# A change to a kernel

A Trainium2 kernel in Tile for eight cores. Each change is traced through the code before it is run; then its result is given, and at the end why.

## The reference

~~~python
import math
import jax, jax.numpy as jnp
from jax import lax
import numpy as np
D_MODEL = 1024
BATCH = 1
SEQ = 1024
DEPTH = 1
D_MIX = D_MODEL
D_SSM = D_MIX // 2
SSM_GROUP = 16
N_SSM_GROUPS = D_SSM // SSM_GROUP
SSM_STATE = 64
N_DIR = 2
D_FOURIER = D_MIX - D_SSM
N_FOURIER_HEADS = 4
FOURIER_HEAD_DIM = D_FOURIER // N_FOURIER_HEADS
D_FF = 2816
CONV_WIDTH = 3
RMS_EPS = 1e-6
DT_MIN = 1e-3
DT_MAX = 1e-1
kernel_name = "hymba_style_s5_fnet_convffn_encoder"
def rmsnorm(x, g):
    xf = x.astype(jnp.float32)
    y = xf * lax.rsqrt(jnp.mean(xf * xf, axis=-1, keepdims=True) + RMS_EPS)
    return (y * g.astype(jnp.float32)).astype(x.dtype)
def _ssm_combine(left, right):
    a_l, b_l = left
    a_r, b_r = right
    return a_r * a_l, a_r * b_l + b_r
def s5_direction(uf, lam_re, lam_im, log_dt, b_re, b_im, c_re, c_im, reverse):
    f32 = jnp.float32
    lam = lax.complex(lam_re.astype(f32), lam_im.astype(f32))
    dt = jnp.exp(log_dt.astype(f32))[:, None]
    lam_bar = jnp.exp(lam * dt)
    b = lax.complex(b_re.astype(f32), b_im.astype(f32))
    b_bar = ((lam_bar - 1.0) / lam)[..., None] * b
    c = lax.complex(c_re.astype(f32), c_im.astype(f32))
    bu = jnp.einsum('gph,blgh->blgp', b_bar, uf)
    a = jnp.broadcast_to(lam_bar, (1, uf.shape[1]) + lam_bar.shape)
    _, states = lax.associative_scan(_ssm_combine, (a, bu), reverse=reverse, axis=1)
    return jnp.einsum('ghp,blgp->blgh', c, states).real
def s5_mixer(u, lam_re, lam_im, log_dt, b_re, b_im, c_re, c_im, d_skip, w_glu, b_glu):
    bsz, L, _ = u.shape
    uf = u.astype(jnp.float32)
    ug = uf.reshape(bsz, L, N_SSM_GROUPS, SSM_GROUP)
    y = (s5_direction(ug, lam_re[0], lam_im[0], log_dt[0], b_re[0], b_im[0], c_re[0], c_im[0], False)
         + s5_direction(ug, lam_re[1], lam_im[1], log_dt[1], b_re[1], b_im[1], c_re[1], c_im[1], True))
    y = (y.reshape(bsz, L, D_SSM) + d_skip.astype(jnp.float32) * uf).astype(u.dtype)
    z = jax.nn.gelu(y)
    return z * jax.nn.sigmoid(z @ w_glu + b_glu)
def fourier_mixer(v, w_fourier):
    bsz, L, _ = v.shape
    vh = v.astype(jnp.float32).reshape(bsz, L, N_FOURIER_HEADS, FOURIER_HEAD_DIM)
    mixed = jnp.fft.fft2(vh, axes=(1, 3), norm='ortho').real.astype(v.dtype)
    out = jnp.einsum('blhc,hcd->blhd', mixed, w_fourier)
    return out.reshape(bsz, L, D_FOURIER)
def conv_ffn(h, w_up, conv_w, conv_b, w_down):
    L = h.shape[1]
    up = h @ w_up
    half = CONV_WIDTH // 2
    padded = jnp.pad(up, ((0, 0), (half, half), (0, 0)))
    conv = conv_b
    for k in range(CONV_WIDTH):
        conv = conv + conv_w[k] * padded[:, k:k + L]
    gate, val = jnp.split(conv, 2, axis=-1)
    return (jax.nn.gelu(gate) * val) @ w_down
def setup_float32(seed: int = 0) -> dict:
    key = jax.random.key(0)
    ks = jax.random.split(key, 24)
    f32 = jnp.float32
    G, P, H = N_SSM_GROUPS, SSM_STATE, SSM_GROUP
    def nrm(k, shape, scale):
        return jax.random.normal(k, shape, f32) * scale
    x = jax.random.normal(ks[0], (BATCH, SEQ, D_MODEL), f32)
    g_mix = 1.0 + nrm(ks[1], (DEPTH, D_MODEL), 0.02)
    w_in = nrm(ks[2], (DEPTH, D_MODEL, D_MIX), D_MODEL ** -0.5)
    ssm_lam_re = -0.5 * jnp.exp(nrm(ks[3], (DEPTH, N_DIR, G, P), 0.05))
    n_idx = jnp.arange(P, dtype=f32)
    ssm_lam_im = math.pi * n_idx + nrm(ks[4], (DEPTH, N_DIR, G, P), 0.01)
    ssm_log_dt = jax.random.uniform(ks[5], (DEPTH, N_DIR, G), f32,
                                    math.log(DT_MIN), math.log(DT_MAX))
    b_scale = (2.0 * H) ** -0.5
    ssm_b_re = nrm(ks[6], (DEPTH, N_DIR, G, P, H), b_scale)
    ssm_b_im = nrm(ks[7], (DEPTH, N_DIR, G, P, H), b_scale)
    c_scale = P ** -0.5
    ssm_c_re = nrm(ks[8], (DEPTH, N_DIR, G, H, P), c_scale)
    ssm_c_im = nrm(ks[9], (DEPTH, N_DIR, G, H, P), c_scale)
    ssm_d = nrm(ks[10], (DEPTH, D_SSM), 1.0)
    w_glu = nrm(ks[11], (DEPTH, D_SSM, D_SSM), D_SSM ** -0.5)
    b_glu = nrm(ks[12], (DEPTH, D_SSM), 0.02)
    w_fourier = nrm(ks[13], (DEPTH, N_FOURIER_HEADS, FOURIER_HEAD_DIM, FOURIER_HEAD_DIM),
                    FOURIER_HEAD_DIM ** -0.5)
    w_out = nrm(ks[14], (DEPTH, D_MIX, D_MODEL), D_MIX ** -0.5)
    g_ffn = 1.0 + nrm(ks[15], (DEPTH, D_MODEL), 0.02)
    w_up = nrm(ks[16], (DEPTH, D_MODEL, 2 * D_FF), D_MODEL ** -0.5)
    conv_w = nrm(ks[17], (DEPTH, CONV_WIDTH, 2 * D_FF), CONV_WIDTH ** -0.5)
    conv_b = nrm(ks[18], (DEPTH, 2 * D_FF), 0.02)
    w_down = nrm(ks[19], (DEPTH, D_FF, D_MODEL), D_FF ** -0.5)
    g_final = 1.0 + nrm(ks[20], (D_MODEL,), 0.02)
    return {
        "x": x, "g_mix": g_mix, "w_in": w_in,
        "ssm_lam_re": ssm_lam_re, "ssm_lam_im": ssm_lam_im, "ssm_log_dt": ssm_log_dt,
        "ssm_b_re": ssm_b_re, "ssm_b_im": ssm_b_im, "ssm_c_re": ssm_c_re, "ssm_c_im": ssm_c_im,
        "ssm_d": ssm_d, "w_glu": w_glu, "b_glu": b_glu, "w_fourier": w_fourier,
        "w_out": w_out, "g_ffn": g_ffn, "w_up": w_up, "conv_w": conv_w, "conv_b": conv_b,
        "w_down": w_down, "g_final": g_final,
    }
def reference_float32(x, g_mix, w_in, ssm_lam_re, ssm_lam_im, ssm_log_dt, ssm_b_re, ssm_b_im,
              ssm_c_re, ssm_c_im, ssm_d, w_glu, b_glu, w_fourier, w_out, g_ffn, w_up,
              conv_w, conv_b, w_down, g_final):
    h = x
    for i in range(DEPTH):
        xn = rmsnorm(h, g_mix[i])
        proj = xn @ w_in[i]
        u = proj[..., :D_SSM]
        v = proj[..., D_SSM:]
        y_ssm = s5_mixer(u, ssm_lam_re[i], ssm_lam_im[i], ssm_log_dt[i], ssm_b_re[i],
                         ssm_b_im[i], ssm_c_re[i], ssm_c_im[i], ssm_d[i], w_glu[i], b_glu[i])
        y_fft = fourier_mixer(v, w_fourier[i])
        h = h + jnp.concatenate([y_ssm, y_fft], axis=-1) @ w_out[i]
        h = h + conv_ffn(rmsnorm(h, g_ffn[i]), w_up[i], conv_w[i], conv_b[i], w_down[i])
    return rmsnorm(h, g_final)
_drawn_inputs = setup_float32
def setup_float32(seed=0):
    import zlib
    import numpy as np
    out = dict(_drawn_inputs(seed))
    spreads = {}
    factors = {'g_mix': 4.707,
     'ssm_lam_re': 8.0,
     'b_glu': 8.0,
     'g_ffn': 4.033,
     'conv_b': 4.046,
     'g_final': 2.95}
    for name, (base, spread) in spreads.items():
        noise = np.random.default_rng([zlib.crc32(name.encode()), seed]).standard_normal(out[name].shape)
        drawn = base * np.exp(spread * noise) if base else spread * noise
        out[name] = __import__('jax').numpy.asarray(drawn.astype(out[name].dtype))
    for name, factor in factors.items():
        out[name] = (out[name] * factor).astype(out[name].dtype)
    return out
def setup_inputs():
    return {k: jnp.asarray(v).astype(jnp.bfloat16) for k, v in setup_float32(0).items()}
def reference(**inputs):
    out = reference_float32(**{k: v.astype(jnp.float32) for k, v in inputs.items()})
    return jax.tree.map(lambda v: v.astype(jnp.bfloat16), out)
~~~

## The kernel

This version passes the check below. Parts that the changes do not touch are left out, as marked.

~~~python
import math
import ml_dtypes
import numpy as np
import concourse.bass as bass
from concourse import mybir
from concourse.libnrt import get_dma_mask_from_physical
from concourse.replica_groups import PhysicalAddress, logical_to_physical_core_id
AF = mybir.ActivationFunctionType
ALU = mybir.AluOpType
BF = mybir.dt.bfloat16
F32 = mybir.dt.float32
ALL = ("core_a", "core_b", "hbm")
GROUPS = [list(range(8))]
TWO_PI = 2.0 * math.pi
NFF = 11
NPRE = 4
NOWN = 3
EPS = 1e-6
MAGIC = 12582912.0
TURN = 2.0 * math.pi * (1 - 1e-6)
C_ID, C_CC, C_SC, C_IOTA, C_ALT = 0, 128, 256, 384, 512
C_END = 514
def input_shard_spec():
    return {
        "ssm_lam_re": (None, None, ALL, None),
        "ssm_lam_im": (None, None, ALL, None),
        "ssm_log_dt": (None, None, ALL),
        "ssm_b_re": (None, None, ALL, None, None),
        "ssm_b_im": (None, None, ALL, None, None),
        "ssm_c_re": (None, None, ALL, None, None),
        "ssm_c_im": (None, None, ALL, None, None),
        "ssm_d": (None, ALL),
        "w_fourier": (None, ("core_a", "core_b"), None, "hbm"),
    }
def _constants():
    c = np.zeros((128, C_END), np.float64)
    p = np.arange(128)
    c[:, C_ID : C_ID + 128] = np.eye(128)
    ang = 2 * np.pi * ((p[:, None] * p[None, :]) % 128) / 128
    c[:, C_CC : C_CC + 128] = np.cos(ang) / np.sqrt(128)
    c[:, C_SC : C_SC + 128] = np.sin(ang) / np.sqrt(128)
    c[:, C_IOTA : C_IOTA + 128] = p[None, :]
    c[:, C_ALT] = 1 / 32
    c[:, C_ALT + 1] = -1 / 32
    tok = 8 * p[:, None] + np.arange(8)[None, :]
    k = np.arange(512)
    ang = 2 * np.pi * ((tok[:, :, None] * k[None, None, :]) % 1024) / 1024
    cs = np.concatenate([np.cos(ang), np.sin(ang)], 2) / 32
    edge = np.zeros((2, 8, 130))
    edge[0, 1:, 0] = 1
    edge[1, :7, 129] = 1
    b = ml_dtypes.bfloat16
    return [np.ascontiguousarray(v).astype(b) for v in (c, cs, edge)]
def _route(arm, rank):
    base = arm.logical - arm.logical % 8
    dst = logical_to_physical_core_id(base + rank)
    return PhysicalAddress.from_phys(dst), get_dma_mask_from_physical(arm.pa.phys, dst)
def kernel(tc, ins, outs):
    nc = tc.nc
    V, S, G, T = nc.vector, nc.scalar, nc.gpsimd, nc.tensor
    out = outs[0]
    c_np, cs_np, ed_np = _constants()
    cst_d = nc.inline_tensor(c_np, "cst")
    cs_d = nc.inline_tensor(cs_np, "cstab")
    ed_d = nc.inline_tensor(ed_np, "edge")
    pid = nc.sync.partition_id()
    x_d = ins["x"]
    with tc.sbuf_pool(name="wp", bufs=1) as wp, tc.psum_pool(name="ps", bufs=8) as pp:
        def ps(shape, dt=F32):
            return pp.tile(shape, dt, tag="b", name="b")
        sp = wp
        def sb(shape, dt, name, pool=None):
            return (pool or sp).tile(shape, dt, name=name, tag=name)
        wup = [sb([128, 2, 1408], BF, f"wup{k}", wp) for k in range(8)]
        wout = sb([128, 8, 1024], BF, "wout", wp)
        wglu = sb([128, 4, 512], BF, "wglu", wp)
        cst = sb([128, C_END], BF, "cst_sb", wp)
        gfin = sb([128, 1024], BF, "gfin", wp)
        vec = sb([128, 96], F32, "vec", wp)
        bgh = sb([128, 4], F32, "bgh", wp)
        xown = sb([128, 1024], BF, "xown", wp)
        xh = sb([128, 1024], BF, "xh", wp)
        hsel = sb([128, 130], BF, "hsel", wp)
        zz = sb([64, 8, 130], BF, "zz", wp)
# ... lines 85 to 91 left out
        hT = sb([128, 8, 130], BF, "hT", wp)
        hg = sb([128, 8, 130], BF, "hg", wp)
        hn = sb([128, 8, 130], BF, "hn", wp)
        hp = sb([128, 8, 130], BF, "hp", wp)
        sq = sb([128, 8, 130], BF, "sq", wp)
        mhalf = sb([128, 8], F32, "mhalf", wp)
        dum = sb([128, 2], F32, "dum", wp)
        ident = cst[:, C_ID : C_ID + 128]
        with tc.sbuf_pool(name="fp", bufs=1) as fp:
            sp = fp
            xr = sb([128, 8, 1024], BF, "xr")
            xT = sb([128, 8, 8, 128], BF, "xT")
            ET = mybir.EngineType
            man = tc.manual_schedule(engines={ET.PE, ET.DVE, ET.Activation, ET.Pool, ET.SP})
            man.__enter__()
            pst = sb([128, 128], BF, "pst")
            ld4 = sb([128, 2], BF, "ld4")
            V.memset(pst[:], 0.0)
            V.memset(dum[:], 0.0)
            S.dma_start(out=ld4[64:68, :], in_=ins["ssm_log_dt"][0].rearrange("d g -> g d"))
            S.dma_start(
                out=pst[0:4, :].rearrange("g (d p) -> g d p", d=2),
                in_=ins["ssm_lam_re"][0].rearrange("d g p -> g d p"),
            )
            S.dma_start(
                out=pst[32:36, :].rearrange("g (d p) -> g d p", d=2),
                in_=ins["ssm_lam_im"][0].rearrange("d g p -> g d p"),
            )
            S.activation(dum[:, 0:1], dum[:, 1:2], AF.Exp)
            nc.sync.dma_start(out=cst[:], in_=cst_d[:, :])
            win = sb([128, 8, 192], BF, "win")
            w_in = ins["w_in"][0].rearrange("(k p) c -> p k c", p=128)
            wf = sb([128, 64], BF, "wf")
            gmx = sb([128, 8], BF, "gmx")
            G.dma_start(out=wf[:], in_=ins["w_fourier"][0, 0])
            nc.sync.dma_start(out=win[:, :, 64:192], in_=w_in[:, :, bass.ds((pid // 2) * 128 + 512, 128)])
            G.dma_start(out=gmx[:], in_=ins["g_mix"][0].rearrange("(k p) -> p k", p=128))
            bst = sb([128, 2, 4, 16], BF, "bst")
            for ri, nm in enumerate(("ssm_b_re", "ssm_b_im")):
                for d in range(2):
                    G.dma_start(
                        out=bst[64 * d : 64 * d + 64, ri],
                        in_=ins[nm][0, d].rearrange("g p h -> p g h"),
                    )
            cstg = sb([64, 2, 2, 64], BF, "cstg")
            for ri, nm in enumerate(("ssm_c_re", "ssm_c_im")):
                S.dma_start(
                    out=cstg[:, ri], in_=ins[nm][0].rearrange("d g h p -> (g h) d p")
                )
            xv = x_d[0].rearrange("(c j) d -> c j d", j=8)
            for j in range(8):
                nc.sync.dma_start(out=xr[:, j, :], in_=xv[:, j, :])
                if j == 1:
                    nc.sync.dma_start(out=win[:, :, 0:64], in_=w_in[:, :, bass.ds(pid * 64, 64)])
            dcol = sb([128, 4], BF, "dcol")
            dc1 = sb([16, 4], BF, "dc1")
            G.dma_start(out=dc1[:], in_=ins["ssm_d"][0].rearrange("(g h) -> h g", h=16))
            cs = sb([128, 8, 1024], BF, "cs")
            for h in range(2):
                nc.sync.dma_start(out=cs[:, 4 * h : 4 * h + 4], in_=cs_d[:, 4 * h : 4 * h + 4, :])
            nc.sync.dma_start(out=wglu[:], in_=ins["w_glu"][0].rearrange("(p k) c -> p k c", k=4))
            wo = ins["w_out"][0].rearrange("(h p k) c -> h p k c", h=2, k=4)
            for h in range(4):
                nc.sync.dma_start(
                    out=wout[:, 2 * h : 2 * h + 2], in_=wo[h // 2, :, 2 * (h % 2) : 2 * (h % 2) + 2]
                )
            vB = sb([128, 128], BF, "vB")
            half = pid % 2
            cw_rows = ins["conv_w"][0].rearrange("k c -> (k c)")
            cw_rows = cw_rows.rearrange("(q s t p) -> s q t p", s=2, t=11, p=128)
            cb_rows = ins["conv_b"][0].rearrange("(q s t p) -> s q t p", s=2, t=11, p=128)
            bgl = sb([128, 4], BF, "bgl")
            nc.sync.dma_start(out=bgl[:], in_=ins["b_glu"][0].rearrange("(p m) -> p m", m=4))
            nc.sync.dma_start(out=xown[:], in_=x_d[0, bass.ds(pid * 128, 128), :])
            V.memset(xh[:], 0.0)
            V.memset(hsel[:], 0.0)
            nc.sync.dma_start(out=xh[0:1, :], in_=x_d[0, bass.ds((pid * 128 + 1023) % 1024, 1), :])
            nc.sync.dma_start(out=xh[1:2, :], in_=x_d[0, bass.ds((pid * 128 + 128) % 1024, 1), :])
            nc.sync.dma_start(out=hsel[0:2, :].unsqueeze(1), in_=ed_d[:, bass.ds(pid, 1), :])
            for q in range(6):
                nc.sync.dma_start(
                    out=vB[11 * q : 11 * q + 11, :], in_=cw_rows[bass.ds(half, 1), q].rearrange("s t p -> (s t) p")
                )
            for q in range(2):
                nc.sync.dma_start(
                    out=vB[66 + 11 * q : 77 + 11 * q, :],
                    in_=cb_rows[bass.ds(half, 1), q].rearrange("s t p -> (s t) p"),
                )
            nc.sync.dma_start(out=vB[88:96, :], in_=ins["g_ffn"][0].rearrange("(t p) -> t p", p=128))
            nc.sync.dma_start(out=gfin[:], in_=ins["g_final"].rearrange("(o d) -> o d", o=1).to_broadcast([128, 1024]))
            wu = ins["w_up"][0].rearrange("(k p) (b s c) -> s k p b c", p=128, b=2, s=2)
            wd = ins["w_down"][0].rearrange("(s t p) c -> s t p c", s=2, p=128)
            def load_up(k):
                for b in range(2):
                    nc.sync.dma_start(
                        out=wup[k][:, b, :], in_=wu[bass.ds(half, 1), k, :, b, :].rearrange("s p c -> (s p) c")
                    )
            for k in range(NPRE):
                load_up(k)
            V.memset(ones[:], 1.0)
            V.memset(zz[:, 0, 0:1], 0.0)
            V.memset(zz[:, 7, 129:130], 0.0)
            V.memset(yf[:, 0, 0:1], 0.0)
            V.memset(yf[:, 7, 129:130], 0.0)
            V.memset(mhalf[:], -0.5)
            X = sb([128, 2, 4, 128], BF, "X")
            V.memset(X[0:64, :, :, 0:1], 0.0)
            V.memset(X[64:128, :, :, 127:128], 0.0)
            bpad = sb([128, 2, 4, 240], BF, "bpad")
            CW = sb([128, 2, 4, 17, 16], BF, "CW")
# ... lines 202 to 204 left out
            NQ = 9
# ... lines 206 to 211 left out
            tps, pjs = {}, {}
            def x_transpose(j):
                tps[j] = ps([128, 8, 128], BF)
                for k in range(8):
                    T.transpose(tps[j][:, k, :], xr[:, j, 128 * k : 128 * k + 128], ident)
            def x_square(j):
                S.activation(junk, xr[:, j, :], AF.Square, accum_out=ss[:, j : j + 1])
            def x_evict(j):
                V.tensor_copy(xT[:, j], tps[j][:])
            def rstd(h):
                s_ = slice(4 * h, 4 * h + 4)
                G.tensor_scalar(rinv[:, s_], ss[:, s_], 1.0 / 1024, EPS, ALU.mult, ALU.add)
                G.tensor_tensor(rinv[:, s_], rinv[:, s_], mhalf[:, 0:4], ALU.pow)
            def project(jp):
                pjs[jp] = ps([128, 2, 192])
                for jj in range(2):
                    for k in range(8):
                        T.matmul(
                            pjs[jp][:, jj, :], xT[:, 2 * jp + jj, k, :], Wc[:, k, :], start=k == 0, stop=k == 7
                        )
            def evict_u(jp):
                V.tensor_mul(
                    utok[:, :, 2 * jp : 2 * jp + 2, :].rearrange("c g j h -> c j g h"),
                    pjs[jp][:, :, 0:64].rearrange("c j (g h) -> c j g h", h=16),
                    rinv[:, 2 * jp : 2 * jp + 2].unsqueeze(2).unsqueeze(3).to_broadcast([128, 2, 4, 16]),
                )
            def evict_v(jp):
                for jj in range(2):
                    j = 2 * jp + jj
                    S.activation(pq[:, j, :], pjs[jp][:, jj, 64:192], AF.Identity, scale=rinv[:, j : j + 1])
# ... lines 242 to 288 left out
            AB = sb([128, 128], BF, "AB")
# ... lines 290 to 335 left out
            BSH = [128, 2, 4, 16]
# ... lines 337 to 348 left out
            BL = sb([128, 2, 4, 128], BF, "BL")
            m1 = sb([128, 2, 4, 144], BF, "m1")
            m2 = sb([128, 2, 4, 144], BF, "m2")
            SH = [128, 4, 8, 16]
            def bc_b(ri):
                return bb[:, ri].unsqueeze(2).to_broadcast(SH)
            def bc_p(ri):
                return pwb[:, ri].rearrange("p j g -> p g j").unsqueeze(3).to_broadcast(SH)
            def v4(m):
                return m[:, :, 0:128].rearrange("p g (j h) -> p g j h", h=16)
            G.tensor_mul(v4(m2[:, 0]), bc_b(1), bc_p(1))
# ... lines 360 to 388 left out
            BT = sb([128, 2, 4, 128], BF, "BT")
# ... lines 390 to 395 left out
            cc = sb([128, 2, 4, 16], F32, "cc")
# ... lines 397 to 405 left out
            U = sb([128, 4, 128], BF, "U")
            CO = sb([128, 2, 4, 8, 16], BF, "CO")
            SQ = [128, 4, NQ, 16]
            def bc_c(ri):
                return cc[:, ri].unsqueeze(2).to_broadcast(SQ)
            def bc_q(ri):
                return pw[:, ri].rearrange("p q g -> p g q").unsqueeze(3).to_broadcast(SQ)
            def v9(m):
                return m.rearrange("p g (j h) -> p g j h", h=16)
            G.tensor_mul(v9(m2[:, 0]), bc_c(1), bc_q(1))
# ... lines 416 to 420 left out
            E = sb([128, 2, 4, 128], BF, "E")
# ... lines 422 to 457 left out
            KM = sb([128, 4, 128], BF, "KM")
# ... lines 459 to 463 left out
            Z = sb([128, 2, 4, 128], BF, "Z")
            def scan(ri):
                V.tensor_tensor_scan(
                    Z[:, ri].rearrange("p g c -> p (g c)"),
                    rdec[:].rearrange("p g c -> p (g c)"),
                    zin[:, ri].rearrange("p g c -> p (g c)"),
                    0.0,
                    ALU.mult,
                    ALU.add,
                )
# ... lines 474 to 497 left out
            for j in range(8):
                T.matmul(op_[:], pq[:, j, 64:128], cs[:, j, 512:1024], start=j == 0, stop=j == 7)
            es = hT[0:64].rearrange("p a b -> p (a b)")[:, 0:513]
            os_ = hg[0:64].rearrange("p a b -> p (a b)")[:, 0:513]
            S.copy(es[:, 0:512], ep[:])
# ... lines 503 to 516 left out
            for g in range(4):
                T.matmul(y_ps[:, g, :], U[:, g, :], KM[:, g, :], start=True, stop=False)
                for ri in range(2):
                    T.matmul(
                        y_ps[:, g, :],
                        X[:, ri, g, :],
                        CO[:, ri, g].rearrange("p j h -> p (j h)"),
                        start=False,
                        stop=ri == 1,
                    )
            Zt = hn[:].rearrange("p a b -> p (a b)")[:, 0:512].rearrange("p (j g h) -> p j g h", j=8, g=4)
            S.activation(
                Zt.rearrange("c j g h -> c g j h"),
# ... lines 530 to 533 left out
            for j in (0, 7, 1, 2, 3, 4, 5, 6):
                T.matmul(
                    z_ps[j // 4][:, j % 4, :], Zt[:, j].rearrange("c g h -> c (g h)"), hid[:], start=True, stop=True
                )
            zo = zz[:, :, 1:129].rearrange("p r (c j) -> p r c j", j=8)
            S.copy(zz[:, 1:8, 0:1], z_ps[1][:, 3, 15:127:16].unsqueeze(2))
            S.copy(zz[:, 0:7, 129:130], z_ps[0][:, 0, 16:128:16].unsqueeze(2))
            V.tensor_copy(zo[:, :, :, 0:4], z_ps[0][:].rearrange("p j (r c) -> p r c j", c=16))
            S.copy(zo[:, :, :, 4:8], z_ps[1][:].rearrange("p j (r c) -> p r c j", c=16))
            man.__exit__(None, None, None)
            vps = ps([128, 96], BF)
            T.transpose(vps[:], vB[0:96, :], cst[0:96, C_ID : C_ID + 96])
            V.tensor_copy(vec[:], vps[:])
            S.mul(bgh[:], bgl[:], 0.5)
            with tc.collective(replica_groups=GROUPS, shared_outs=[fP[:], zP[:]], sems=2) as cc:
                for n, (dst, src) in enumerate(((fP, yf), (zP, zz))):
                    inc = cc.remote_dma_broadcast_einops(
                        dst[:], src[:], remote_sem=cc.sems[n], rearrange="R (P Q) S F -> S (R P) Q F",
                        sizes={"Q": 4},
                    )
                    cc.wait_inc(cc.sems[n], inc.ins.remote_sem_inc() if hasattr(inc, "ins") else inc, acquire=[dst[:]])
            for k in range(NPRE, 8):
                G.memset(wup[k][0:1, :, 0:1], 0.0)
                load_up(k)
        with tc.sbuf_pool(name="lp", bufs=1, reuse_waits="tile") as lp:
            wdn = []
            def load_dn(t):
                G.memset(wdn[t][0:1, 0:1], 0.0)
                nc.sync.dma_start(out=wdn[t][:], in_=wd[bass.ds(half, 1), t].rearrange("s p c -> (s p) c"))
            for t in range(NFF):
                wdn.append(sb([128, 1024], BF, f"wdn{t}", lp))
            for t in range(5):
                load_dn(t)
            gath = sb([128, 8, 1024], BF, "gath", lp)
            hb = [ps([128, 3, 130]) for _ in range(3)]
            def hps(m):
                return hb[m // 3][:, m % 3, :]
            for m in range(8):
                T.matmul(
                    hps(m), xh[:, 128 * m : 128 * m + 128], hsel[:], start=m % 3 == 0, stop=False,
                    skip_group_check=True,
                )
                T.matmul(
                    hps(m)[:, 1:129], xown[:, 128 * m : 128 * m + 128], ident, start=False, stop=False,
                    skip_group_check=True,
                )
            for k in range(4):
                for m in range(8):
                    T.matmul(
                        hps(m), wout[:, 4 + k, 128 * m : 128 * m + 128], fP[:, k, :], start=False, stop=False,
                        skip_group_check=True,
                    )
            for m in range(4):
                g_ps = ps([128, 130])
                for k in range(4):
                    T.matmul(g_ps[:], wglu[:, k, m:512:4], zP[:, k, :], start=k == 0, stop=k == 3)
                S.activation(gt[:, m, :], g_ps[:], AF.Tanh, bias=bgh[:, m : m + 1], scale=1.0)
                V.scalar_tensor_tensor(zg[:, m], gt[:, m], 1.0, zP[:, m], ALU.add, ALU.mult)
            for m in range(8):
                for k in range(4):
                    T.matmul(
                        hps(m), wout[:, k, 128 * m : 128 * m + 128], zg[:, k, :], start=False, stop=k == 3,
                        skip_group_check=True,
                    )
                S.activation(sq[:, m, :], hps(m), AF.Square)
                V.tensor_scalar_mul(hg[:, m, :], hps(m), vec[:, 88 + m : 89 + m])
            s_ps = ps([128, 2])
            rh = sb([128, 2], F32, "rh", wp)
            V.memset(rh[:], 1.0)
            for m in range(8):
                T.matmul(s_ps[:, 0:1], sq[:, m, 0:128], ones[:, 0:1], start=m == 0, stop=m == 7)
                T.matmul(
                    s_ps[0:2, 1:2], sq[:, m, 128:130], ones[:, 0:1], start=False, stop=m == 7, skip_group_check=True
                )
            V.tensor_scalar(rh[:, 0:1], s_ps[:, 0:1], 1.0 / 1024, EPS, ALU.mult, ALU.add)
            V.tensor_scalar(rh[0:2, 1:2], s_ps[0:2, 1:2], 1.0 / 1024, EPS, ALU.mult, ALU.add)
            G.tensor_tensor(rh[:], rh[:], mhalf[:, 0:2], ALU.pow)
            dgh = sb([128, 130], BF, "dgh", wp)
            V.tensor_scalar_mul(dgh[:, 0:128], ident, rh[:, 0:1])
            V.tensor_scalar_mul(dgh[0:2, 128:130], cst[0:2, C_ID : C_ID + 2], rh[0:2, 1:2])
            rb_ps = ps([128, 130])
            T.matmul(rb_ps[:, 0:128], ones[:], dgh[:, 0:128], start=True, stop=True)
            T.matmul(rb_ps[:, 128:130], ones[0:2, :], dgh[0:2, 128:130], start=True, stop=True)
            rbs = sb([128, 130], BF, "rbs", wp)
            V.tensor_copy(rbs[:], rb_ps[:])
            for q in range(4):
                V.tensor_mul(
                    hn[:, 2 * q : 2 * q + 2, :], hg[:, 2 * q : 2 * q + 2, :],
                    rbs[:].unsqueeze(1).to_broadcast([128, 2, 130]),
                )
            for m in range(8):
                S.copy(hT[:, m, :], hps(m))
            def to_peer(cc, dst, src):
                for arm in tc.SwitchCoreId([mybir.EngineType.Pool], n=128):
                    pa, mask = _route(arm, (arm.logical % 8) ^ 1)
                    cc.remote_dma(
                        dst, src, remote_sem=cc.sems[0], pid=pa.pnc, routing_id=pa.rid, dma_engine_mask=mask
                    )
                cc.wait_inc(cc.sems[0], 16, acquire=[dst])
            with tc.collective(
                replica_groups=GROUPS, shared_outs=[hp[:]], sems=1, alternate_barrier_sems=True
            ) as cc:
                to_peer(cc, hp[:], hn[:])
            op = lp
            o_ps = [ps([128, 512]) for _ in range(4)]
            for t in range(5, NFF):
                load_dn(t)
            ps_out = sb([128, 1024], BF, "ps_out", lp)
            ps_in = sb([128, 1024], BF, "ps_in", lp)
            def ffn(i, src, acc, first, last):
                u_p = ps([128, 2, 130])
                for b in range(2):
                    for k in range(8):
                        T.matmul(
                            u_p[:, b, :], wup[k][:, b, 128 * i : 128 * i + 128], src[:, k, :],
                            start=k == 0, stop=k == 7,
                        )
                cv = op.tile([128, 2, 128], F32, tag="cv", name="cv", bufs=3)
                ga = op.tile([128, 128], F32, tag="ga", name="ga", bufs=3)
                hh = op.tile([128, 128], BF, tag="hh", name="hh", bufs=3)
                for b in range(2):
                    t = i + 11 * b
                    S.activation(
                        cv[:, b, :], u_p[:, b, 1:129], AF.Identity,
                        bias=vec[:, 66 + t : 67 + t], scale=vec[:, 22 + t : 23 + t],
                    )
                    V.scalar_tensor_tensor(
                        cv[:, b, :], u_p[:, b, 0:128], vec[:, t : t + 1], cv[:, b, :], ALU.mult, ALU.add
                    )
                    V.scalar_tensor_tensor(
                        cv[:, b, :], u_p[:, b, 2:130], vec[:, 44 + t : 45 + t], cv[:, b, :], ALU.mult, ALU.add
                    )
                S.activation(ga[:], cv[:, 0, :], AF.Gelu_apprx_tanh)
                V.tensor_mul(hh[:], ga[:], cv[:, 1, :])
                for h in range(2):
                    T.matmul(
                        acc[h][:], hh[:], wdn[i][:, 512 * h : 512 * h + 512], start=first, stop=last,
                        skip_group_check=True,
                    )
            for i in range(NOWN):
                ffn(i, hn, o_ps[0:2], i == 0, False)
            for i in range(NFF):
                ffn(i, hp, o_ps[2:4], i == 0, i == NFF - 1)
            S.copy(ps_out[:, 0:512], o_ps[2][:])
            V.tensor_copy(ps_out[:, 512:1024], o_ps[3][:])
            with tc.collective(
                replica_groups=GROUPS, shared_outs=[ps_in[:]], sems=1, alternate_barrier_sems=True
            ) as cc:
                to_peer(cc, ps_in[:], ps_out[:])
            for i in range(NOWN, NFF):
                if i == NOWN:
                    for h in range(2):
                        for m in range(4):
                            T.matmul(
                                o_ps[h][:, 128 * m : 128 * m + 128], hT[:, 4 * h + m, 1:129], ident,
                                start=False, stop=False, skip_group_check=True,
                            )
                if i == NFF - 1:
                    for h in range(2):
                        T.matmul(
                            o_ps[h][:], ident, ps_in[:, 512 * h : 512 * h + 512], start=False, stop=False,
                            skip_group_check=True,
                        )
                ffn(i, hn, o_ps[0:2], False, i == NFF - 1)
            fs = op.tile([128, 2], F32, name="fs")
            jf = op.tile([128, 1024], BF, name="jf")
            og = op.tile([128, 1024], F32, name="og")
            for h in range(2):
                c = slice(512 * h, 512 * h + 512)
                S.activation(jf[:, c], o_ps[h][:], AF.Square, scale=1.0 / 32, accum_out=fs[:, h : h + 1])
                V.tensor_mul(og[:, c], o_ps[h][:], gfin[:, c])
            fr = op.tile([128, 1], F32, name="fr")
            V.scalar_tensor_tensor(fr[:], fs[:, 0:1], EPS, fs[:, 1:2], ALU.add, ALU.add)
            G.tensor_tensor(fr[:], fr[:], mhalf[:, 0:1], ALU.pow)
            of = op.tile([128, 1024], BF, name="of")
            V.tensor_scalar_mul(of[:, 0:640], og[:, 0:640], fr[:])
            S.mul(of[:, 640:1024], og[:, 640:1024], fr[:])
            with tc.collective(
                replica_groups=GROUPS, shared_outs=[gath[:]], sems=7, alternate_barrier_sems=True
            ) as cc:
                for arm in tc.SwitchCoreId([ET.Pool, ET.SP], n=128):
                    r = arm.logical % 8
                    if r:
                        pa, mask = _route(arm, 0)
                        cc.remote_dma(
                            gath[:, r, :], of[:], remote_sem=cc.sems[r - 1], pid=pa.pnc, routing_id=pa.rid,
                            dma_engine_mask=mask,
                        )
                    else:
                        cc.wait_entry_barrier(synchronizes=[gath[:]])
                        nc.sync.dma_start(out=out[0, 0:128, :], in_=of[:])
                        for q in (2, 1, 3, 4, 6, 5, 7):
                            src = logical_to_physical_core_id(arm.logical + q)
                            n = bin(get_dma_mask_from_physical(src, arm.pa.phys)).count("1")
                            cc.wait_inc(cc.sems[q - 1], n, acquire=[gath[:, q, :]])
                            nc.sync.dma_start(out=out[0, 128 * q : 128 * q + 128, :], in_=gath[:, q, :])
~~~

## The check

Each version is built for the chip and then run in the instruction-level simulator with its race detector on. The run must end, and the outputs must be finite and agree with the reference within bounds. A version can fail by a data race, a semaphore race, a deadlock, NaN or inf, wrong values, a read of memory that it has not written, or a refusal by the build. The simulator fills memory that was never written with NaN and refuses most reads of bytes that still belong to an earlier tile. Tile gives a tile its slot at its first write; tiles of one tag take their slots in the order in which the code first writes them, while other ready work may be reordered; a deadlock over slots is found when the kernel is built.

## Change 1, to the kernel above

~~~diff
--- before.py
+++ after.py
@@ -13,8 +13,9 @@
 GROUPS = [list(range(8))]
 TWO_PI = 2.0 * math.pi
 NFF = 11
-NPRE = 4
-NOWN = 3
+NPRE = 5
+NOWN = 4
+NDN = 4
 EPS = 1e-6
 MAGIC = 12582912.0
 TURN = 2.0 * math.pi * (1 - 1e-6)
@@ -147,37 +148,41 @@
             dc1 = sb([16, 4], BF, "dc1")
             G.dma_start(out=dc1[:], in_=ins["ssm_d"][0].rearrange("(g h) -> h g", h=16))
             cs = sb([128, 8, 1024], BF, "cs")
-            for h in range(2):
-                nc.sync.dma_start(out=cs[:, 4 * h : 4 * h + 4], in_=cs_d[:, 4 * h : 4 * h + 4, :])
-            nc.sync.dma_start(out=wglu[:], in_=ins["w_glu"][0].rearrange("(p k) c -> p k c", k=4))
-            wo = ins["w_out"][0].rearrange("(h p k) c -> h p k c", h=2, k=4)
-            for h in range(4):
-                nc.sync.dma_start(
-                    out=wout[:, 2 * h : 2 * h + 2], in_=wo[h // 2, :, 2 * (h % 2) : 2 * (h % 2) + 2]
-                )
             vB = sb([128, 128], BF, "vB")
             half = pid % 2
             cw_rows = ins["conv_w"][0].rearrange("k c -> (k c)")
             cw_rows = cw_rows.rearrange("(q s t p) -> s q t p", s=2, t=11, p=128)
             cb_rows = ins["conv_b"][0].rearrange("(q s t p) -> s q t p", s=2, t=11, p=128)
             bgl = sb([128, 4], BF, "bgl")
-            nc.sync.dma_start(out=bgl[:], in_=ins["b_glu"][0].rearrange("(p m) -> p m", m=4))
-            nc.sync.dma_start(out=xown[:], in_=x_d[0, bass.ds(pid * 128, 128), :])
             V.memset(xh[:], 0.0)
             V.memset(hsel[:], 0.0)
-            nc.sync.dma_start(out=xh[0:1, :], in_=x_d[0, bass.ds((pid * 128 + 1023) % 1024, 1), :])
-            nc.sync.dma_start(out=xh[1:2, :], in_=x_d[0, bass.ds((pid * 128 + 128) % 1024, 1), :])
-            nc.sync.dma_start(out=hsel[0:2, :].unsqueeze(1), in_=ed_d[:, bass.ds(pid, 1), :])
+            small = [
+                (bgl[:], ins["b_glu"][0].rearrange("(p m) -> p m", m=4)),
+                (hsel[0:2, :].unsqueeze(1), ed_d[:, bass.ds(pid, 1), :]),
+                (xh[0:1, :], x_d[0, bass.ds((pid * 128 + 1023) % 1024, 1), :]),
+                (xh[1:2, :], x_d[0, bass.ds((pid * 128 + 128) % 1024, 1), :]),
+            ]
             for q in range(6):
-                nc.sync.dma_start(
-                    out=vB[11 * q : 11 * q + 11, :], in_=cw_rows[bass.ds(half, 1), q].rearrange("s t p -> (s t) p")
-                )
+                small.append((vB[11 * q : 11 * q + 11, :], cw_rows[bass.ds(half, 1), q].rearrange("s t p -> (s t) p")))
             for q in range(2):
-                nc.sync.dma_start(
-                    out=vB[66 + 11 * q : 77 + 11 * q, :],
-                    in_=cb_rows[bass.ds(half, 1), q].rearrange("s t p -> (s t) p"),
-                )
-            nc.sync.dma_start(out=vB[88:96, :], in_=ins["g_ffn"][0].rearrange("(t p) -> t p", p=128))
+                small.append(
+                    (vB[66 + 11 * q : 77 + 11 * q, :], cb_rows[bass.ds(half, 1), q].rearrange("s t p -> (s t) p"))
+                )
+            small.append((vB[88:96, :], ins["g_ffn"][0].rearrange("(t p) -> t p", p=128)))
+            def load_small(n):
+                for _ in range(n):
+                    o, i = small.pop(0)
+                    nc.sync.dma_start(out=o, in_=i)
+            for h in range(2):
+                nc.sync.dma_start(out=cs[:, 4 * h : 4 * h + 4], in_=cs_d[:, 4 * h : 4 * h + 4, :])
+                load_small(3)
+            nc.sync.dma_start(out=wglu[:], in_=ins["w_glu"][0].rearrange("(p k) c -> p k c", k=4))
+            load_small(1)
+            wo = ins["w_out"][0].rearrange("(h p k) c -> h p k c", h=2, k=4)
+            for h in (1, 0):
+                nc.sync.dma_start(out=wout[:, 4 * h : 4 * h + 4], in_=wo[h])
+                load_small(3)
+            nc.sync.dma_start(out=xown[:], in_=x_d[0, bass.ds(pid * 128, 128), :])
             nc.sync.dma_start(out=gfin[:], in_=ins["g_final"].rearrange("(o d) -> o d", o=1).to_broadcast([128, 1024]))
             wu = ins["w_up"][0].rearrange("(k p) (b s c) -> s k p b c", p=128, b=2, s=2)
             wd = ins["w_down"][0].rearrange("(s t p) c -> s t p c", s=2, p=128)
@@ -553,18 +558,20 @@
                     )
                     cc.wait_inc(cc.sems[n], inc.ins.remote_sem_inc() if hasattr(inc, "ins") else inc, acquire=[dst[:]])
             for k in range(NPRE, 8):
-                G.memset(wup[k][0:1, :, 0:1], 0.0)
+                G.tensor_copy(wup[k][0:1, :, 0:1], zz[0:1, 0:2, 1:2])
                 load_up(k)
         with tc.sbuf_pool(name="lp", bufs=1, reuse_waits="tile") as lp:
             wdn = []
             def load_dn(t):
-                G.memset(wdn[t][0:1, 0:1], 0.0)
+                if t >= NDN:
+                    G.tensor_copy(wdn[t][0:1, 0:1], hn[0:1, 7, 0:1])
                 nc.sync.dma_start(out=wdn[t][:], in_=wd[bass.ds(half, 1), t].rearrange("s p c -> (s p) c"))
             for t in range(NFF):
                 wdn.append(sb([128, 1024], BF, f"wdn{t}", lp))
-            for t in range(5):
+            for t in range(NDN):
                 load_dn(t)
-            gath = sb([128, 8, 1024], BF, "gath", lp)
+            ga0 = sb([128, 8, 512], BF, "ga0", lp)
+            ga1 = sb([128, 8, 514], BF, "ga1", lp)
             hb = [ps([128, 3, 130]) for _ in range(3)]
             def hps(m):
                 return hb[m // 3][:, m % 3, :]
@@ -634,13 +641,15 @@
                 replica_groups=GROUPS, shared_outs=[hp[:]], sems=1, alternate_barrier_sems=True
             ) as cc:
                 to_peer(cc, hp[:], hn[:])
+            man = tc.manual_schedule(engines={ET.PE})
+            man.__enter__()
             op = lp
             o_ps = [ps([128, 512]) for _ in range(4)]
-            for t in range(5, NFF):
+            for t in range(NDN, NFF):
                 load_dn(t)
             ps_out = sb([128, 1024], BF, "ps_out", lp)
             ps_in = sb([128, 1024], BF, "ps_in", lp)
-            def ffn(i, src, acc, first, last):
+            def up(i, src, own):
                 u_p = ps([128, 2, 130])
                 for b in range(2):
                     for k in range(8):
@@ -650,7 +659,10 @@
                         )
                 cv = op.tile([128, 2, 128], F32, tag="cv", name="cv", bufs=3)
                 ga = op.tile([128, 128], F32, tag="ga", name="ga", bufs=3)
-                hh = op.tile([128, 128], BF, tag="hh", name="hh", bufs=3)
+                if own:
+                    hh = op.tile([128, 128], BF, name=f"ho{i}")
+                else:
+                    hh = op.tile([128, 128], BF, tag="hh", name="hh", bufs=4)
                 for b in range(2):
                     t = i + 11 * b
                     S.activation(
@@ -665,65 +677,85 @@
                     )
                 S.activation(ga[:], cv[:, 0, :], AF.Gelu_apprx_tanh)
                 V.tensor_mul(hh[:], ga[:], cv[:, 1, :])
+                return hh
+            def down(i, hh, o, h, first, last):
+                T.matmul(
+                    o[:], hh[:], wdn[i][:, 512 * h : 512 * h + 512], start=first, stop=last, skip_group_check=True
+                )
+            ho, hq = {}, {}
+            def down_peer(i):
                 for h in range(2):
-                    T.matmul(
-                        acc[h][:], hh[:], wdn[i][:, 512 * h : 512 * h + 512], start=first, stop=last,
-                        skip_group_check=True,
-                    )
+                    down(i, hq[i], o_ps[2 + h], h, i == 0, i == NFF - 1)
             for i in range(NOWN):
-                ffn(i, hn, o_ps[0:2], i == 0, False)
+                ho[i] = up(i, hn, True)
             for i in range(NFF):
-                ffn(i, hp, o_ps[2:4], i == 0, i == NFF - 1)
+                hq[i] = up(i, hp, False)
+                if i >= 2:
+                    down_peer(i - 2)
+            for i in range(2):
+                ho[NOWN + i] = up(NOWN + i, hn, True)
+                down_peer(NFF - 2 + i)
             S.copy(ps_out[:, 0:512], o_ps[2][:])
             V.tensor_copy(ps_out[:, 512:1024], o_ps[3][:])
+            man.__exit__(None, None, None)
             with tc.collective(
                 replica_groups=GROUPS, shared_outs=[ps_in[:]], sems=1, alternate_barrier_sems=True
             ) as cc:
                 to_peer(cc, ps_in[:], ps_out[:])
-            for i in range(NOWN, NFF):
-                if i == NOWN:
-                    for h in range(2):
-                        for m in range(4):
-                            T.matmul(
-                                o_ps[h][:, 128 * m : 128 * m + 128], hT[:, 4 * h + m, 1:129], ident,
-                                start=False, stop=False, skip_group_check=True,
-                            )
-                if i == NFF - 1:
-                    for h in range(2):
+            man = tc.manual_schedule(engines={ET.PE})
+            man.__enter__()
+            for i in range(NOWN + 2, NFF):
+                ho[i] = up(i, hn, True)
+            S.activation(dum[:, 0:1], ho[NFF - 1][:, 0:1], AF.Sqrt, scale=0.0)
+            og0 = op.tile([128, 512], BF, name="og0")
+            og1 = op.tile([128, 512], F32, name="og1")
+            fs = op.tile([128, 2], F32, name="fs")
+            jf = op.tile([128, 512], BF, name="jf")
+            for h in range(2):
+                for m in range(4):
+                    T.matmul(
+                        o_ps[h][:, 128 * m : 128 * m + 128], hT[:, 4 * h + m, 1:129], ident,
+                        start=m == 0, stop=False, skip_group_check=True,
+                    )
+                for i in range(NFF):
+                    if i == NFF - 1:
                         T.matmul(
                             o_ps[h][:], ident, ps_in[:, 512 * h : 512 * h + 512], start=False, stop=False,
                             skip_group_check=True,
                         )
-                ffn(i, hn, o_ps[0:2], False, i == NFF - 1)
-            fs = op.tile([128, 2], F32, name="fs")
-            jf = op.tile([128, 1024], BF, name="jf")
-            og = op.tile([128, 1024], F32, name="og")
-            for h in range(2):
-                c = slice(512 * h, 512 * h + 512)
-                S.activation(jf[:, c], o_ps[h][:], AF.Square, scale=1.0 / 32, accum_out=fs[:, h : h + 1])
-                V.tensor_mul(og[:, c], o_ps[h][:], gfin[:, c])
-            fr = op.tile([128, 1], F32, name="fr")
-            V.scalar_tensor_tensor(fr[:], fs[:, 0:1], EPS, fs[:, 1:2], ALU.add, ALU.add)
-            G.tensor_tensor(fr[:], fr[:], mhalf[:, 0:1], ALU.pow)
-            of = op.tile([128, 1024], BF, name="of")
-            V.tensor_scalar_mul(of[:, 0:640], og[:, 0:640], fr[:])
-            S.mul(of[:, 640:1024], og[:, 640:1024], fr[:])
+                    down(i, ho[i], o_ps[h], h, False, i == NFF - 1)
+                S.activation(jf[:], o_ps[h][:], AF.Square, scale=1.0 / 32, accum_out=fs[:, h : h + 1])
+                V.tensor_mul((og0, og1)[h][:], o_ps[h][:], gfin[:, 512 * h : 512 * h + 512])
+            ms = op.tile([128, 1], F32, name="ms")
+            of1 = op.tile([128, 514], BF, name="of1")
+            fr = of1[:, 512:514].bitcast(F32)
+            V.scalar_tensor_tensor(ms[:], fs[:, 0:1], EPS, fs[:, 1:2], ALU.add, ALU.add)
+            S.activation(ms[:], ms[:], AF.Sqrt)
+            V.reciprocal(fr, ms[:])
+            V.tensor_scalar_mul(of1[:, 0:512], og1[:], fr)
+            man.__exit__(None, None, None)
             with tc.collective(
-                replica_groups=GROUPS, shared_outs=[gath[:]], sems=7, alternate_barrier_sems=True
+                replica_groups=GROUPS, shared_outs=[ga0[:], ga1[:]], sems=7, alternate_barrier_sems=True
             ) as cc:
-                for arm in tc.SwitchCoreId([ET.Pool, ET.SP], n=128):
+                for arm in tc.SwitchCoreId([ET.Pool, ET.SP, ET.DVE], n=128):
                     r = arm.logical % 8
                     if r:
                         pa, mask = _route(arm, 0)
-                        cc.remote_dma(
-                            gath[:, r, :], of[:], remote_sem=cc.sems[r - 1], pid=pa.pnc, routing_id=pa.rid,
-                            dma_engine_mask=mask,
-                        )
+                        for dst, src in ((ga0, og0), (ga1, of1)):
+                            cc.remote_dma(
+                                dst[:, r, :], src[:], remote_sem=cc.sems[r - 1], pid=pa.pnc, routing_id=pa.rid,
+                                dma_engine_mask=mask,
+                            )
                     else:
-                        cc.wait_entry_barrier(synchronizes=[gath[:]])
-                        nc.sync.dma_start(out=out[0, 0:128, :], in_=of[:])
-                        for q in (2, 1, 3, 4, 6, 5, 7):
+                        cc.wait_entry_barrier(synchronizes=[ga0[:], ga1[:]])
+                        def finish_rows(q, a, b):
+                            rows = slice(128 * q, 128 * q + 128)
+                            nc.sync.dma_start(out=out[0, rows, 512:1024], in_=b[:, 0:512])
+                            V.tensor_scalar_mul(a, a, b[:, 512:514].bitcast(F32))
+                            nc.sync.dma_start(out=out[0, rows, 0:512], in_=a)
+                        finish_rows(0, og0[:], of1[:])
+                        for q in (1, 3, 5, 4, 7, 2, 6):
                             src = logical_to_physical_core_id(arm.logical + q)
                             n = bin(get_dma_mask_from_physical(src, arm.pa.phys)).count("1")
-                            cc.wait_inc(cc.sems[q - 1], n, acquire=[gath[:, q, :]])
-                            nc.sync.dma_start(out=out[0, 128 * q : 128 * q + 128, :], in_=gath[:, q, :])
+                            cc.wait_inc(cc.sems[q - 1], 2 * n, acquire=[ga0[:, q, :], ga1[:, q, :]])
+                            finish_rows(q, ga0[:, q, :], ga1[:, q, :])
~~~

### Trace

1. Hunks in order.
   - Constants: `NPRE` 5, `NOWN` 4, new `NDN` 4.
   - Input loads: small DMAs collected in `small` and issued by `load_small`; `wout` loaded as two halves.
   - Gates: `wup[k]` and `wdn[t]` take copies from `zz` and `hn` in place of memsets; `wdn[0..3]` take none.
   - `gath` becomes `ga0` [128,8,512] and `ga1` [128,8,514].
   - FFN: two PE `manual_schedule` sections, `ffn` split into `up` and `down`, tiles `ho{i}`, `hh` with 4 buffers, banks `o_ps[0..3]` first written in another order.
   - Tail: `og0`, `og1`, `jf`, `ms`, `of1` with `fr` as a bitcast of its last two columns; Sqrt and reciprocal replace the Pool pow.
   - Gather: two remote DMAs per sender on one semaphore, wait `2 * n`; DVE joins the switch and scales on core 0.

2. Small loads. The list holds 4 + 6 + 2 + 1 = 13 entries. `load_small` takes 3+3, then 1, then 3+3 = 13, so none is left out and no pop meets an empty list. `vB` rows 0..65, 66..87 and 88..95 are all loaded before the transpose of rows 0:96. `hsel` and `xh` still follow `V.memset(xh[:], 0.0)` and `V.memset(hsel[:], 0.0)` in code. Those memsets wait on no SP load, so the manual order of SP and DVE gains no cycle.

3. `wout`. Formerly h=2 wrote `wout[:, 4:6]` from `wo[1, :, 0:2]`, and h=3 wrote 6:8 from `wo[1, :, 2:4]`. Now `wo[1]` is [128,4,1024] into `wout[:, 4:8]`. The mapping is the same and both halves are loaded.

4. Gates. `G.tensor_copy(wup[k][0:1, :, 0:1], zz[0:1, 0:2, 1:2])` is [1,2,1] on both sides, bf16, in SBUF, on partition 0. `zz` columns 1:129 are written by `zo`. The broadcast only reads `zz`, so a second reader is harmless. For k=5..7 both halves of `wup[k]` are then loaded; k=0..4 load earlier. `wdn[t]` for t=4..10 reads `hn[0:1, 7, 0:1]`, written by the q=3 multiply before that code. For t=0..3 the DMA itself is the first write and carries the wait for the old `fp` bytes. Could a DMA land on live `fp` data? The slot is given at the first write and Tile places the waits there, as for any tile.

5. Space in `lp`. `ga0` plus `ga1` is 8192 + 8224 = 16416 bytes against 16384. The `ho` tiles add 11 × 256 = 2816. `og` 4096, `jf` 2048 and `of` 2048 become 1024 + 2048, 1024 and 1028. Growth is small and closes here.

6. Do the `ho` tiles share one slot? Each is `op.tile([128, 128], BF, name=f"ho{i}")` without a tag in a pool of `bufs=1`. All eleven stay live until the final loops. If the tag were taken from the Python variable `hh`, they would fight over the slots. The explicit name is distinct for each i, and the natural reading is that the tag defaults to that name. The printed lines do not settle it fully; it stays a small doubt.

7. Peer loop. At i=0: `hq[0]` is made. At i=2: `up(2)`, then `down_peer(0)` with start. At i=10: `down_peer(8)`. The tail loop gives `up(4)`, `down_peer(9)`, `up(5)`, `down_peer(10)` with stop. Each index 0..10 occurs once. Writing `hq[i]` with 4 slots needs `hq[i-4]` released; its matmul stands after `up(i-2)`, ahead of `up(i)` in PE order. No cycle arises. `cv` and `ga` are freed by ACT and DVE work of an earlier trip, independent of later PE work.

8. PSUM slots. The three `hb` banks are freed by the `hT` copies, which precede the section. `o_ps[2]` and `o_ps[3]` are first written at `down_peer(0)`; `o_ps[0]` and `o_ps[1]` only in the last loops. At most two accumulators plus `u_p` tiles are live in the peer phase, and up to four banks of accumulators with the peer pair released by the `ps_out` copies. Eight slots suffice with the fixed order.

9. Accumulation in `o_ps[h]`. The m=0 transpose-like matmul has `start=m == 0` and writes columns 0:128; m=1..3 have start False on the other columns. Is stale or NaN PSUM added there? The Trainium skill's PSUM page states that a `first_mm` matmul clears the bits of the whole 2 KiB bank for the quadrants written, so m=1..3 meet clear bits and overwrite. All 128 partitions are written. Eleven `down` calls and one `ps_in` matmul then add, and i=10 stops. Own i run 0..3, 4, 5, 6..10, so every `ho` exists. The value is the former sum.

10. `ps_in` order. PE needs `ps_in` only at i=10 of each h. The send needs `ps_out`, which depends on the first manual section. Neither peer's send depends on a PE reaching that point, so the exchange cannot wait on itself.

11. Tail arithmetic. `fs` holds two halves of the mean of squares; `ms` = sum + EPS, then Sqrt and reciprocal, equal to the old power. The dummy `S.activation(dum[:, 0:1], ho[NFF - 1][:, 0:1], AF.Sqrt, scale=0.0)` takes the root of 0 from a finite written tile. ScalarE and VectorE both read `o_ps[h]`; Tile serialises a pair of engines on one bank. `jf` is rewritten by the same engine under Tile's tracking.

12. Bitcast. `of1` rows have 1028 bytes and `fr` begins at byte 1024, a multiple of 4; viewed as F32 the row is 257 elements. In `ga1`, slice q starts its scalar at 1028q + 1024: 1024 at q=0, 4108 at q=3, 8220 at q=7, all multiples of 4. This keeps the SBUF page's rule that an operand starts at a multiple of its element size. Reciprocal writes `fr` before `of1[:, 0:512]` is scaled by it, through the same tile.

13. Semaphores. Core r issues `ga0[:, r, :]` from `og0` and `ga1[:, r, :]` from `of1`, each raising `cc.sems[r - 1]` by n. The single wait is `2 * n`, the full total, so no partial set can meet it. The DMA page warns of two DMAs on one semaphore where an intermediate count is awaited; here only the total is. The loop 1,3,5,4,7,2,6 covers all seven senders.

14. Core 0. `finish_rows` reads `b`, scales `a` in place on DVE, then stores it. Both halves are acquired by one wait; DVE is listed in the switch. In-place operands coincide exactly, so no partial overlap occurs. `og0` is written in place only in arms with r = 0, while arms with r nonzero send `og0`. Is that a race? One core runs one arm, so the send and the write never meet in one core. How the builder orders accesses across exclusive arms is not shown; the earlier arms already mixed waits and sends on `gath`. Columns 0:512 and 512:1024 of all 1024 rows are stored. The extra bf16 rounding of `og0` is small.

15. No fault follows from the printed lines. The riskiest new access is the DVE in-place write of `ga0[:, q, :]` after remote arrival, closed by `cc.wait_inc(cc.sems[q - 1], 2 * n, acquire=[ga0[:, q, :], ga1[:, q, :]])`. Remaining doubts are the default tag of `ho{i}` and builder handling of DVE inside the switch. The forecast is a pass.

Verdict before the run: it passes the check (chance of passing: 77 in 100).

### Result

The version produced NaN or inf.

~~~text
concourse.bass_interp.WorkerFailure: Worker process crashed during simulation: 5 (exit code 1), 6 (exit code 1), 7 (exit code 1), 8 (exit code 1)
Worker 5 raised bass_rust.NonfiniteError: of1_1914 has 1 nan elements, 0.0015199416342412452%
(The other workers' errors are in this exception's `raised`, and on stderr.)
~~~

## Trying a fix

Worker 5 reports one NaN in `of1_1914`. The tile has 128 × 514 = 65792 bf16 elements, and 1/65792 is the printed 0.0015199416 %, so all of `of1` was examined as bf16. The message does not print the instruction; the whole-tile reader is the send of `src[:]` for `(ga1, of1)`. `V.reciprocal(fr, ms[:])` writes a finite fp32 through `fr = of1[:, 512:514].bitcast(F32)`. Its low half, taken as bf16, is NaN when bits 14 to 7 are all ones and bits 6 to 0 are not zero. This declaration set off the fault. The same bytes lie in `ga1`. A repair can keep the fp32 scale in an fp32 element: packing rows as F32 does that without rounding it, and a pair of finite bf16 values is always finite fp32, since the upper half supplies the exponent.

~~~diff
--- before.py
+++ after.py
@@ -572,5 +572,5 @@
                 load_dn(t)
             ga0 = sb([128, 8, 512], BF, "ga0", lp)
-            ga1 = sb([128, 8, 514], BF, "ga1", lp)
+            ga1 = sb([128, 8, 257], F32, "ga1", lp)
             hb = [ps([128, 3, 130]) for _ in range(3)]
             def hps(m):
@@ -728,10 +728,10 @@
                 V.tensor_mul((og0, og1)[h][:], o_ps[h][:], gfin[:, 512 * h : 512 * h + 512])
             ms = op.tile([128, 1], F32, name="ms")
-            of1 = op.tile([128, 514], BF, name="of1")
-            fr = of1[:, 512:514].bitcast(F32)
+            of1 = op.tile([128, 257], F32, name="of1")
+            fr = of1[:, 256:257]
             V.scalar_tensor_tensor(ms[:], fs[:, 0:1], EPS, fs[:, 1:2], ALU.add, ALU.add)
             S.activation(ms[:], ms[:], AF.Sqrt)
             V.reciprocal(fr, ms[:])
-            V.tensor_scalar_mul(of1[:, 0:512], og1[:], fr)
+            V.tensor_scalar_mul(of1[:, 0:256].bitcast(BF), og1[:], fr)
             man.__exit__(None, None, None)
             with tc.collective(
@@ -751,6 +751,6 @@
                         def finish_rows(q, a, b):
                             rows = slice(128 * q, 128 * q + 128)
-                            nc.sync.dma_start(out=out[0, rows, 512:1024], in_=b[:, 0:512])
-                            V.tensor_scalar_mul(a, a, b[:, 512:514].bitcast(F32))
+                            nc.sync.dma_start(out=out[0, rows, 512:1024], in_=b[:, 0:256].bitcast(BF))
+                            V.tensor_scalar_mul(a, a, b[:, 256:257])
                             nc.sync.dma_start(out=out[0, rows, 0:512], in_=a)
                         finish_rows(0, og0[:], of1[:])
~~~

Every whole-row access of `of1` and `ga1` is now fp32 and finite, while bf16 views cover only the 512 values. Rows stay 1028 bytes, `ga1` stays 8224 bytes per partition, and the send keeps equal dtypes and its semaphore counts. The new risk is the bitcast from fp32 down to bf16, for a DVE output and a DMA source. A fault in the core 0 arm, which the early stop could have hidden, also remains possible. Chance of passing: 86 in 100.

The patched version passed the check.

The run confirms that `of1` and `ga1` packed as F32 pass, together with the rest of change 1; the patched version was not run on a chip. It does not show which instruction raised the error. The patch quiets the check: the program computes and moves the same bytes under another dtype. It gives up no overlap and no part of the change. Both tiles are mended, but no run tested the `ga1` lines alone.

## Why change 1 failed

The rule is that the simulator judges finiteness in the dtype under which bytes are accessed, whatever they encode. The message's share fits only a count of bf16 elements, and bf16 is both the declared dtype of `of1` and the dtype of the send. That the dtype of the access decides, and not the declaration, is inferred. A random low half-word is NaN in about one case in 256, and each core has 128 of them.

Before the change `fr` was its own `[128, 1]` F32 tile and never left the core; `of`, which was sent, held only bf16 results.

On a chip only the checker objects: the send has bf16 on both sides and copies bytes, and every arithmetic reader of the two columns uses the F32 view.

The trace in hindsight. Step 12 went wrong. It took up `fr = of1[:, 512:514].bitcast(F32)`, checked the byte offsets, which are right, their alignment and the order of the writes. It never asked what the fp32 bytes are under the dtype of `of1 = op.tile([128, 514], BF, name="of1")`, which `src[:]` uses for the send. Step 15's "No fault follows from the printed lines" falls with it, since those lines are printed; the in-place write of `ga0[:, q, :]` that it calls the riskiest is kept in the patched version.

Step 13 treats `cc.wait_inc` as a wait that something executes. It only declares the gain; the later accesses to the buffers in `acquire=` wait for the count. The total `2 * n` is still the right one.

Step 5 left out the fourth `hh` buffer, 256 bytes more, which does not alter its finding. Step 6's doubt about the `ho` tags was not a fault: the patched version keeps that line and passes.

To carry over. When a change stores fp32 bits inside a tile declared bf16, ask what the low half-words look like as bf16 under a finiteness check. Packing finite bf16 pairs inside an fp32 tile does not have that problem.
